# A change to a kernel

A Trainium2 kernel in raw Bass. Each change is traced through the code before it is run; then its result is given, and at the end why.

## The inputs

From the reference program:

~~~python
D_MODEL = 1024
BATCH = 1
SEQ = 512
DEPTH = 2
CHUNK = 64
EPS = 1e-6
PLE_DIM = 256
D_FF = 2816
FFN_RES = 0.5
N_EVEN = (DEPTH + 1) // 2
N_ODD = DEPTH // 2
GLA_HEADS = 4
GLA_V = D_MODEL // 2
GLA_DV = GLA_V // GLA_HEADS
GLA_QK = GLA_V // 2
GLA_DK = GLA_QK // GLA_HEADS
GLA_RANK = 16
GLA_GATE_TEMP = 16.0
LRU_WIDTH = D_MODEL // 2
LRU_BLOCKS = 8
LRU_BW = LRU_WIDTH // LRU_BLOCKS
CONV_W = 4
LRU_C = 8.0
MIX0_SPLITS = [int(c) for c in np.cumsum([GLA_QK, GLA_QK, GLA_V, GLA_V, GLA_RANK, LRU_WIDTH])]
MIX0_COLS = 2 * GLA_QK + 2 * GLA_V + GLA_RANK + 2 * LRU_WIDTH
MIX0_OUT = GLA_V + LRU_WIDTH
HG_DK = 128
HG_HEADS = D_MODEL // HG_DK
HG_DV = 128
HG_K = HG_HEADS * HG_DK
HG_V = HG_HEADS * HG_DV
MIX1_SPLITS = [HG_K, 2 * HG_K, 2 * HG_K + HG_V]
MIX1_COLS = 2 * HG_K + 2 * HG_V
MLA_HEADS = 8
QK_NOPE_DIM = 64
QK_ROPE_DIM = 32
V_HEAD_DIM = 64
Q_LORA_RANK = 256
KV_LORA_RANK = 128
QK_HEAD_DIM = QK_NOPE_DIM + QK_ROPE_DIM
D_ATTN = MLA_HEADS * V_HEAD_DIM
def setup_inputs(seed=0):
    out = dict(first_inputs(seed))
    for name, value in second_inputs(seed + 1).items():
        if name != "x":
            out[name + "_2"] = value
    return out
def setup_inputs(seed=0):
    import zlib
    import numpy as np
    out = dict(_drawn_inputs(seed))
    spreads = {}
    factors = {'ple_norm': 4.833,
     'gla_gate_bias': 3.187,
     'gla_head_norm': 2.734,
     'lru_conv_b': 2.976,
     'lru_ba': 8.0,
     'lru_bx': 8.0,
     'hgrn_lb_logits': 8.0,
     'hgrn_head_norm': 2.746,
     'norm2_w_2': 2.731,
     'b_ada_2': 3.376,
     'q_a_norm_w_2': 8.0,
     'kv_a_norm_w_2': 8.0,
     'q_nope_norm_w_2': 8.0,
     'q_pe_norm_w_2': 8.0,
     'k_nope_norm_w_2': 8.0,
     'k_pe_norm_w_2': 8.0,
     'conv_b_2': 8.0,
     'd_skip_2': 3.068,
     'ssd_norm_w_2': 4.032}
    for name, (base, spread) in spreads.items():
        noise = np.random.default_rng([zlib.crc32(name.encode()), seed]).standard_normal(out[name].shape)
        drawn = base * np.exp(spread * noise) if base else spread * noise
        out[name] = __import__('jax').numpy.asarray(drawn.astype(out[name].dtype))
    for name, factor in factors.items():
        out[name] = (out[name] * factor).astype(out[name].dtype)
    return out
~~~

## The kernel

This version passes the check below. Parts that the changes do not touch are left out, as marked.

~~~python
import numpy as np
from contextlib import ExitStack
import concourse.bass as bass
from concourse import mybir
F32 = mybir.dt.float32
F32R = mybir.dt.float32r
I32 = mybir.dt.int32
ALU = mybir.AluOpType
ACT = mybir.ActivationFunctionType
AX = mybir.AxisListType
MUL, ADD, SUB, MAX, MIN = ALU.mult, ALU.add, ALU.subtract, ALU.max, ALU.min
D, S, NF, FT, EPS = 1024, 512, 2816, 22, 1e-6
# ... lines 13 to 44 left out
    def own(self):
        if self.prev is not None:
            self.wait_ge(*self.prev)
# ... lines 48 to 62 left out
    def f(self, out, in_, func, **kw):
        return self.issue(lambda e: e.activation(out, in_, func, **kw))
# ... lines 65 to 111 left out
DEFERRED = ("ffn", "mix0", "mix1", "ple")
# ... lines 113 to 116 left out
def build(nc, I, out):
    with ExitStack() as ctx:
# ... lines 119 to 167 left out
        one = small[:, 55:56]
# ... lines 169 to 174 left out
        sm = small[:, 120:160]
# ... lines 176 to 190 left out
        lo_part, x_new, summed, worked = signal("lo_part"), signal("x_new"), signal("summed"), signal("worked")
# ... lines 192 to 375 left out
        def pe_program(e):
# ... lines 377 to 379 left out
            def step(g):
                if g in ada_due:
# ... lines 382 to 384 left out
                    pe.mm(b[:, 0:1], adab[:, 0:128], one)
                    pe.mm(b[:, 1:2], adab[:, 128:256], one).then_inc(formed, ("ada", i))
# ... lines 387 to 413 left out
            def product(s, name, ah, al, key, keep=False):
                g = G_of[(s, *name)]
                if g in begun:
                    banks.drop((s, *name))
                    return
                step(g)
                b = banks.take((s, *name), True, freed(s, name))
                hi, lo = weights(g)
                kt = hi.shape[1]
                for k in range(kt):
                    operand(key, k)
                    done = pe.three(b[:, :], hi[:, k, :], lo[:, k, :], ah[:, k, :], al[:, k, :], k == 0, k == kt - 1)
                done.then_inc(used, g)
                pe.advance()
                if not keep:
                    banks.drop((s, *name))
# ... lines 430 to 474 left out
            def entered(s):
# ... lines 476 to 495 left out
                pe.mm(row[:, 0:424], one.to_broadcast([128, 128]), adab[:, 0:424]).then_inc(formed, (s, "row"))
# ... lines 497 to 499 left out
            def opened(s, names):
# ... lines 501 to 506 left out
                for k in range(8):
# ... lines 508 to 520 left out
                    if k == 3:
                        b = banks.take((s, "c"))
                        pe.wait_ge(worked, (s, "shift"))
                        pe.mm(b[:, 0:1], adab[:, 0:128], one)
                        pe.mm(b[:, 1:2], adab[:, 128:256], one).then_inc(formed, (s, "c"))
# ... lines 526 to 814 left out
            def mix2(s, nxt):
# ... lines 816 to 929 left out
                def states():
# ... lines 931 to 947 left out
                    pe.mm(b[:, 0:32], one.to_broadcast([128, 128]), sq[0][:, 0:32]).then_inc(formed, (s, "ends"))
# ... lines 949 to 1034 left out
                    along((s, "al", 0), sm[:, 0:4])
# ... lines 1036 to 1071 left out
                along((s, "al", 1), sm[:, 4:8])
# ... lines 1073 to 1110 left out
        def act_program(e):
# ... lines 1112 to 1124 left out
            def product(s, *name):
                g = G_of[(s, *name)]
                if g in begun:
                    return
                step(g)
                act.advance()
# ... lines 1131 to 1284 left out
            def ple(s, nxt):
                normed = norm_tile if nxt[0] in DEFERRED else gained
                for k in range(8):
                    product(s, "gate", k)
                    if k == 7:
                        for t in range(2):
                            normed(nxt, t)
# ... lines 1292 to 1295 left out
                normed(nxt, 2)
                squares(nxt, 7)
                normed(nxt, 3)
                if nxt[0] == "final":
                    step(G_of[(normed_by(nxt), "T", 0)])
                for t in range(4, 8):
                    normed(nxt, t)
# ... lines 1303 to 1309 left out
            def mix0(s, nxt):
                Gc = sm[:, 0:16].rearrange("p (j c) -> p j c", j=2)
# ... lines 1312 to 1315 left out
                def decay():
# ... lines 1317 to 1322 left out
                    act.f(w2, w2, ACT.Exp, scale=-1.0).then_inc(curved, (s, "exp"))
# ... lines 1324 to 1327 left out
                    for j in range(2):
                        act.wait_ge(worked, (s, "scan", 1))
                        act.f(Gc[:, j, :], A(16 + j).rearrange("p (c n) -> p c n", n=64)[:, :, 63], ACT.Exp,
# ... lines 1331 to 1333 left out
                    act.f(w2, w2, ACT.Exp, scale=1 / 16).then_inc(curved, (s, "dec"))
# ... lines 1335 to 1343 left out
                def lru():
# ... lines 1345 to 1351 left out
                    def decays(t0):
                        for t in (t0, t0 + 1):
# ... lines 1354 to 1356 left out
                            act.f(A(ga[t]), A(30 + t), ACT.Exp, scale=clam[:, t:t + 1]).then_inc(curved, (s, "a", t))
# ... lines 1358 to 1420 left out
            def mix1(s, nxt):
                Gc = ar[:, 43, 0:64].rearrange("p (h c) -> p h c", h=8)
                def decay(g):
# ... lines 1424 to 1431 left out
                    act.f(w4, w4, ACT.Exp, scale=-1.0).then_inc(curved, (s, "e1", g))
# ... lines 1433 to 1442 left out
                    act.f(w4, w4, ACT.Exp, scale=-1.0).then_inc(curved, (s, "e2", g))
# ... lines 1444 to 1448 left out
                    for t in ts:
                        act.wait_ge(worked, (s, "scan", ts[3]))
                        act.f(Gc[:, t, :], A(16 + t).rearrange("p (c n) -> p c n", n=64)[:, :, 63], ACT.Exp).then_inc(curved, (s, "gc", t))
                    yield 1
                    act.wait_ge(worked, (s, "rest", ts[3]))
                    act.f(w4, w4, ACT.Exp).then_inc(curved, (s, "dec", g))
# ... lines 1455 to 1498 left out
            def mix2(s, nxt):
# ... lines 1500 to 1525 left out
                act.f(w8[32:40, :], w8[32:40, :], ACT.Exp, scale=-1.0).then_inc(curved, (s, "dexp"))
# ... lines 1527 to 1585 left out
                def scores(hd):
                    m = t8[hd % 3]
                    for q in (0, 2, 3, 1):
# ... lines 1589 to 1595 left out
                        e = act.f(P(hd, q), b[:, o:o + 128 * q + 128], ACT.Exp, bias=m[:, q:q + 1], scale=-1.0, accum_out=m[:, 4 + q:5 + q])
# ... lines 1597 to 1605 left out
                        if hd > 1:
                            act.wait_ge(formed, (s, "val", hd - 2))
                        act.f(PT(hd, k), ps(key)[:, 0:512 - 128 * k], ACT.Copy).then_inc(left(key), key)
                def states():
                    als = T1[0][:, 64:160]
                    al = als[:, 0:32].rearrange("p (b h) -> p b h", b=4)
                    cd = als[:, 32:64].rearrange("p (b h) -> p b h", b=4)
                    de = als[:, 64:96].rearrange("p (b h) -> p b h", b=4)
                    nacs = T1[0][:, 32:64].rearrange("p (b h) -> p b h", b=4)
                    xd = [sp[:, 4 + i, :] for i in range(4)]
                    Bt = [sp[:, 8, :], sp[:, 9, :]]
                    E2 = [T3[1][:, :], sp[:, 13, :]]
                    def turned(t):
                        act.wait_ge(formed, (s, "xt", t))
                        act.f(Bt[t - 4], ps((s, "xt", t))[:, :], ACT.Copy).then_inc(left((s, "xt", t)), (s, "xt", t))
                    def weigh(t):
                        for hd in (2 * t, 2 * t + 1):
                            key = (s, "w", hd)
                            act.wait_ge(formed, key)
                            act.wait_ge(formed, (s, "y", t - 2) if t > 1 else (s, "sn", 2))
                            W = xd[hd % 4].rearrange(tok4, b=4)
                            for c in range(4):
                                w = act.f(W[:, c, :], ps(key)[:, 128 * c:128 * c + 128], ACT.Exp, bias=nacs[:, c, hd:hd + 1], scale=-1.0)
                                w.then_inc(*((curved, (s, "we", hd, c)) if c < 3 else (left(key), key)))
                        act.wait_ge(formed, (s, "e", t))
                        if t > 1:
                            act.wait_ge(*((formed, (s, "ys", 1)) if t == 3 else (worked, (s, "y01"))))
                        act.f(E2[t % 2], ps((s, "e", t))[:, :], ACT.Exp, scale=-1.0).then_inc(left((s, "e", t)), (s, "e", t))
                    def frames(t):
                        act.wait_ge(worked, (s, "yg", t))
                        act.f(E2[t % 2], A(16 + t), ACT.Square).then_inc(squared, (s, "y", t))
                    act.wait_ge(worked, (s, "de"))
                    act.f(cd, al, ACT.Exp, scale=-1.0).then_inc(curved, (s, "cd"))
                    act.f(de, de, ACT.Exp).then_inc(curved, (s, "de"))
                    yield 1
                    turned(4)
                    turned(5)
                    act.wait_ge(worked, (s, "ad"))
                    act.wait_ge(used, G_of[(s, "z", 3)])
                    act.f(hl[:, 6, :], A(43), ACT.Copy).then_inc(hi_part, (s, "ad"))
                    yield 1
                    yield 1
                    yield 1
                    weigh(0)
                    yield 1
                    weigh(1)
                    yield 1
                    frames(0)
                    yield 1
                    frames(1)
                    weigh(2)
                    yield 1
                    weigh(3)
                    yield 1
                    frames(2)
                    yield 1
                    frames(3)
                    yield 1
                ssd = states()
                fill = iter(BETWEEN)
                def between():
                    name = next(fill, None)
                    if name is None:
                        next(ssd, 0)
                    elif name[0] == "xb":
                        convolved(name[1])
                    elif name == ("z", 2):
                        gate(2)
                    else:
                        act.wait_ge(worked, (s, "conv", 7))
                        for i in range(2):
                            act.f(A(16 + 4 * i, 4), A(16 + 4 * i, 4), ACT.Silu).then_inc(curved, (s, "xb", i))
# ... lines 1678 to 1683 stand in the diff
                for hd in range(10):
                    if hd < 8:
                        scores(hd)
                    if hd < 7:
                        heads_turned(hd + 1)
                    between()
                    if 0 < hd < 9:
                        turn(hd - 1)
                    between()
                while next(ssd, 0):
                    pass
                for k in (0, 4, 1, 5, 2, 3, 6, 7):
                    j = k % 4
                    if k < 4:
                        act.wait_ge(formed, (s, "cat", j))
                        part((s, "c", j), ps((s, "cat", j))[:, :], ch[:, j, :])
                    else:
                        act.wait_ge(*(left_of((s, "al", j // 2)) if j % 2 else (worked, (s, "yn", j))))
                        part((s, "c", k), A(16 + j), ch[:, k, :])
                begin(s, [("out", 0), ("out", 1)])
                out_product(s, nxt, True)
            def constants():
                act.wait_ge(left("vt12"), "vt12")
                act.f(c_act, cols("c", 0, 8), ACT.Silu).then_inc(curved, "c_act")
                yield 1
                a0, a1, a2 = (t8[i][:, 0:4] for i in range(3))
                act.f(a0, cols("lru_lambda", 0, 4), ACT.Abs).then_inc(curved, "lam0")
                act.own()
                act.f(a1, a0, ACT.Exp, scale=-1.0).then_inc(curved, "lam1")
                act.own()
                act.f(a2, a1, ACT.Ln, bias=1.0).then_inc(curved, "lam2")
                yield 1
                act.wait_ge(worked, "lb in")
                act.f(t8[1], t8[1], ACT.Exp).then_inc(curved, "lb0")
                act.f(t8[2], t8[2], ACT.Exp).then_inc(curved, "lb1")
                yield 1
                yield 1
                act.wait_ge(worked, "onelb")
                act.f(lnlb, t8[5], ACT.Ln).then_inc(curved, "lnlb")
                act.f(ln1lb, onelb, ACT.Ln).then_inc(curved, "ln1lb")
                act.f(acol[32:40, :], cols("a_log", 0, 2)[32:40, :], ACT.Exp).then_inc(curved, "a_exp")
                yield 1
                yield 1
                yield 1
                act.wait_ge(worked, "angle")
                act.f(turns[:, 1, :, :], angle, ACT.Sin).then_inc(curved, "sin")
                act.f(turns[:, 0, :, :], angle, ACT.Sin, scale=0.5).then_inc(curved, "half")
                act.own()
                act.f(turns[:, 0, :, :], turns[:, 0, :, :], ACT.Square).then_inc(curved, "half2")
                yield 1
            act.wait_ge(pooled, "ident")
            act.f(identr[:, :], ident0, ACT.Copy).then_inc(curved, "ident")
            act.wait_ge(pooled, "v0")
            vectors(act, 0)
            act.wait_ge(pooled, "above")
            act.f(above[:, :], above0, ACT.Copy).then_inc(curved, "above")
            for t in (1, 3, 5, 7):
                act.wait_ge(formed, ("xin", t))
                act.f(x[:, t, :], ps(("xin", t))[:, :], ACT.Copy).then_inc(curved, ("xin", t))
            act.wait_ge(left("vt0"), "vt0")
            step(-2)
            for t in range(8):
                after(STAGES[0], t)
                if t == 0:
                    step(-1)
            con = constants()
            enter(STAGES[0])
            act.beside(con)
            for i, s in enumerate(STAGES):
                if i == 1:
                    act.finish(con)
                {"ffn": ffn, "ffn2": ffn, "mix0": mix0, "mix1": mix1, "mix2": mix2, "ple": ple, "final": final}[s[0]](s, NEXT[s])
        def dve_program(e):
# ... lines 1757 to 1806 left out
            def product(s, *name):
                g = G_of[(s, *name)]
                if g in begun:
                    return
                step(g)
                dve.advance()
# ... lines 1813 to 2003 left out
            def ple(s, nxt):
# ... lines 2005 to 2021 left out
                normed = norm_tile if nxt[0] in DEFERRED else gained
# ... lines 2023 to 2035 left out
                normed(nxt, 0)
                normed(nxt, 1)
                add(7)
                for t in (2, 3):
                    normed(nxt, t)
# ... lines 2041 to 2045 left out
                for t in range(4, 8):
                    normed(nxt, t)
# ... lines 2048 to 2051 left out
            def rescaled(t):
                s = ("final",)
                dve.wait_ge(*left_of(("al", s)))
                dve.stt(x[:, t, :], x[:, t, :], col("final_norm", t), R[:, :], MUL, MUL).then_inc(x_new, (s, t))
# ... lines 2056 to 2079 left out
            def mix0(s, nxt):
                cm = A(13)
                Gc = sm[:, 0:16].rearrange("p (j c) -> p j c", j=2)
# ... lines 2083 to 2176 left out
                def frames(j):
                    for q in range(2):
                        c = slice(16 + 8 * j + 4 * q, 20 + 8 * j + 4 * q)
                        dve.wait_ge(squared, (s, "o", j, q))
                        dve.rsum(sm[:, c], sq[q][:, :].rearrange(tok4, b=4)).then_inc(worked, (s, "osum", j, q))
                    c = slice(16 + 8 * j, 24 + 8 * j)
                    dve.own()
                    dve.ts(sm[:, c], sm[:, c], 1 / 128, MUL, s2=EPS, op1=ADD).then_inc(worked, (s, "ov", j))
                def scaled(j):
                    dst = A(22 + 2 * j, 2).rearrange("p a (i q n) -> p a i q n", i=2, q=2)
                    for q in range(2):
                        k = (s, "o", j, q)
                        r = sm[:, 16 + 8 * j + 4 * q:20 + 8 * j + 4 * q].rearrange("p (a i) -> p a i", a=2)
# ... lines 2190 to 2240 left out
            def mix1(s, nxt):
# ... lines 2242 to 2313 left out
                def frames(j):
                    for q in range(2):
                        c = slice(8 * j + 4 * q, 8 * j + 4 * q + 4)
                        dve.wait_ge(squared, (s, "o", j, q))
                        dve.rsum(sm[:, c], T1[q][:, :].rearrange(tok4, b=4)).then_inc(worked, (s, "osum", j, q))
                    c = slice(8 * j, 8 * j + 8)
                    dve.own()
                    dve.ts(sm[:, c], sm[:, c], 1 / 128, MUL, s2=EPS, op1=ADD).then_inc(worked, (s, "om", j))
                def scaled(j):
                    for q in range(2):
                        k = (s, "o", j, q)
                        r = sm[:, 8 * j + 4 * q:8 * j + 4 * q + 4].unsqueeze(2).to_broadcast([128, 4, 128])
                        dve.wait_ge(pooled, (s, "or", j))
                        dve.tt(A(24 + 2 * j + q).rearrange(tok4, b=4), ps(k)[:, :].rearrange(tok4, b=4), r, MUL).then_inc(left(k), k)
                def turn(*heads):
                    for hd in heads:
                        k = (s, "tt", hd)
                        dve.wait_ge(formed, k)
                        dve.wait_ge(curved, (s, "g", hd))
                        dve.stt(A(16 + hd), ps(k)[:, :], col("hgrn_head_norm"), A(8 + hd), MUL, MUL).then_inc(left(k), k)
                        part((s, "c", hd), A(16 + hd), ch[:, hd, :], cl[:, hd, :]).then_inc(lo_part, (s, "c", hd))
                def gate(t):
                    product(s, "g", t)
                    scaled_out(s, ("g", t), A(8 + t))
                states(0)
                gate(0)
                frames(0)
                states(1)
                gate(1)
                scaled(0)
                frames(1)
                states(2)
                gate(2)
                scaled(1)
                frames(2)
                states(3)
                gate(3)
                scaled(2)
                frames(3)
                gate(4)
                scaled(3)
                gate(5)
                turn(0, 1, 2, 3)
                gate(6)
                turn(4, 5)
                gate(7)
                turn(6, 7)
                begin(s, [("out", 0), ("out", 1)])
                out_product(s, nxt, rest=True)
            def mix2(s, nxt):
                l = s[1]
                SC = 96.0 ** -0.5
                Tt, Kt = A(4, 4), A(34, 4)
                Qt = ar[:, 28:34, :].rearrange("p a n -> p (a n)").rearrange("p (b n) -> p b n", b=4)
                Qs = ar[:, 18:24, :].rearrange("p a n -> p (a n)").rearrange("p (b n) -> p b n", b=4)
                st, em, m8 = A(38)[:, 0:12], A(38)[:, 12:20], A(38)[:, 20:28]
                ss, rs = A(38)[:, 64:160], A(38)[:, 160:256]
                signed = A(3)[:, 0:128]
                kq = t8[3][:, 0:1]
                dt, ad, w8 = sq[1], A(43), acc
                cm = sq[0][:, :]
                TKt = T1[0][:, 0:64].rearrange("p (a b h) -> p a b h", a=2, b=4)
                for i in range(2):
                    w = rowv[:, 16 + 64 * i + 32 * l:48 + 64 * i + 32 * l]
                    for j, (a, n, f) in enumerate(((0, 32, 1.0), (16, 16, -1.0), (0, 16, 1.0))):
                        c = 64 * i + (0, 32, 48)[j]
                        dve.ts(signed[:, c:c + n], w[:, a:a + n], f * (-SC if i else 1.0), MUL).then_inc(worked, (s, "signed", i, j))
                dve.stt(kq, col("q_nope", l), -SC, col("k_nope", l), MUL, MUL).then_inc(worked, (s, "kq"))
                root = rtok if l else r2
                dve.wait_ge(pooled, ("rtok", s) if l else ("r2", ("final",)))
                dve.wait_ge(*left_of((s, "row")))
                for t in range(4):
                    k = (s, "T", "tok", 0, t)
                    dve.wait_ge(used, G_of[(s, "T", 3)])
                    dve.stt(Tt[:, t, 0:424], ps(k)[:, 0:424], root[:, t:t + 1], A(12)[:, 0:424], MUL, ADD).then_inc(left(k), k)
                def conv_from(t):
                    dve.wait_ge(*left_of((s, "xb", t)))
                    conv((s, "conv", t), A(16 + t), T3[t % 2][:, :], lambda j: col("conv_w", 32 * l + 8 * j + t), col("conv_b", 8 * l + t))
                def convolved(t):
# ... lines 2393 to 2401 stand in the diff
                    dve.stt(cl[:, c, :], ps((s, "tt", c))[:, :], scale, ch[:, c, :].bitcast(F32), MUL, SUB).then_inc(lo_part, (s, "a", c))
                Ts = A(24, 4)
                dve.wait_ge(squared, (s, "T"))
                for i, (a, n) in enumerate(((0, 256), (256, 128), (384, 32))):
                    dve.rsum(st[:, 4 * i:4 * i + 4], Ts[:, :, a:a + n]).then_inc(worked, (s, "tsum") if i == 2 else (s, "tsum", i))
                dve.own()
                dve.ts(m8[:, 0:4], st[:, 4:8], 1 / 128, MUL, s2=EPS, op1=ADD).then_inc(worked, (s, "m8", 0))
                dve.ts(m8[:, 4:8], st[:, 8:12], 1 / 32, MUL, s2=EPS, op1=ADD).then_inc(worked, (s, "m8"))
                dve.ts(em[:, 0:4], st[:, 0:4], EPS / 256, MUL, s2=EPS * EPS, op1=ADD).then_inc(worked, (s, "em", 0))
                dve.ts(em[:, 4:8], st[:, 4:8], EPS / 128, MUL, s2=EPS * EPS, op1=ADD).then_inc(worked, (s, "em"))
                k = (s, "dt")
                dve.wait_ge(curved, (s, "dabs"))
                dve.ts(dt[32:40, :], ps(k)[32:40, :], col("dt_bias", l)[32:40, :], ADD, s2=0.0, op1=MAX).then_inc(left(k), k)
                product(s, "xb", 1)
                step(G_of[(s, "kv")])
                for k in range(4):
                    dve.wait_ge(formed, (s, "kn", k))
                    dve.copy(Kt[:, k, :], ps((s, "kn", k))[:, :]).then_inc(left((s, "kn", k)), (s, "kn", k))
                conv_from(1)
                if l == 0:
                    for t in range(4, 8):
                        rescaled(t)
                step(G_of[(s, "qu", 0)])
                def by_head(a, n, sd):
                    return a.rearrange("p b (h n) -> p b h n", n=n)[:, :, 4 * sd:4 * sd + 4, :]
                def stats(a, sd, i):
                    return a[:, 48 * sd + 16 * i:48 * sd + 16 * i + 16].rearrange("p (b h) -> p b h", b=4)
                def over(sd, i, e, n):
                    r = stats(ss, sd, i)
                    dve.own()
                    return dve.stt(r, r, 1 / n, e.unsqueeze(2).to_broadcast([128, 4, 4]), MUL, ADD)
                def sums(sd):
                    dve.wait_ge(squared, (s, "q", sd))
                    q = Qs.rearrange("p b (h n) -> p b h n", n=96)[:, :, 4 * sd:4 * sd + 4, :]
                    for i, (a, n) in ((1, (0, 64)), (2, (64, 32))):
                        dve.rsum(stats(ss, sd, i), q[:, :, :, a:a + n]).then_inc(worked, (s, "qsum", sd, i))
                    over(sd, 1, em[:, 0:4], 64).then_inc(worked, (s, "ss", sd, 1))
                    over(sd, 2, em[:, 0:4], 32).then_inc(worked, (s, "ss", sd))
                def normed(sd):
                    c = slice(48 * sd, 48 * sd + 48)
                    dve.wait_ge(curved, (s, "root", sd))
                    dve.recip(rs[:, c], ss[:, c]).then_inc(worked, (s, "rs", sd))
                    pe = by_head(Qt, 96, sd)[:, :, :, 64:96]
                    t2 = A(14, 2).rearrange("p a n -> p (a n)").rearrange("p (b h n) -> p b h n", b=4, n=32)[:, :, 4 * sd:4 * sd + 4, :]
                    CW, SW = (A(38)[:, a:a + 128].rearrange(tok4, b=4).unsqueeze(2).to_broadcast([128, 4, 4, 32]) for a in (256, 384))
                    dve.own()
                    dve.tt(pe, pe, stats(rs, sd, 2).unsqueeze(3).to_broadcast([128, 4, 4, 32]), MUL).then_inc(worked, (s, "qpn", sd))
                    dve.own()
                    dve.wait_ge(pooled, (s, "kpe"))
                    for h in range(2):
                        dve.tt(t2[:, :, :, 16 * h:16 * h + 16], pe[:, :, :, 16 - 16 * h:32 - 16 * h], SW[:, :, :, 16 * h:16 * h + 16],
                               MUL).then_inc(worked, (s, "qps", sd, h))
                    dve.own()
                    dve.tt(pe, pe, CW, MUL).then_inc(worked, (s, "qpc", sd))
                    dve.own()
                    dve.tt(pe, pe, t2, ADD).then_inc(worked, (s, "qpe", sd))
                def normed_nope(sd):
                    q, kn = by_head(Qt, 96, sd)[:, :, :, 0:64], by_head(Kt, 64, sd)
                    dve.wait_ge(worked, (s, "rs", sd))
                    dve.tt(q, q, stats(rs, sd, 1).unsqueeze(3).to_broadcast([128, 4, 4, 64]), MUL).then_inc(worked, (s, "qn", sd))
                    dve.tt(kn, kn, stats(rs, sd, 0).unsqueeze(3).to_broadcast([128, 4, 4, 64]), MUL).then_inc(worked, (s, "qkn", sd))
                dve.wait_ge(squared, (s, "k"))
                for sd in range(2):
                    dve.rsum(stats(ss, sd, 0), by_head(A(24, 4), 64, sd)).then_inc(worked, (s, "ksum") if sd else (s, "ksum", 0))
                for sd in range(2):
                    over(sd, 0, em[:, 4:8], 64).then_inc(worked, (s, "ssk", sd))
                step(G_of[(s, "qu", 1)])
                sums(0)
                for k in range(4):
                    if k < 3:
                        dve.wait_ge(formed, (s, "qu", 1, k))
                    else:
                        dve.wait_ge(used, G_of[(s, "qu", 1)])
                    dve.copy(Qt[:, k, 384:768], ps((s, "qu", 1, k))[:, 0:384]).then_inc(left((s, "qu", 1, k)), (s, "qu", 1, k))
                step(G_of[(s, "z", 0)])
                normed(0)
# ... lines 2478 to 2489 stand in the diff
                    for q in (0, 2, 3, 1):
                        b = ps((s, "sc", hd, 0 if q == 2 else q))
                        o = 128 if q == 2 else 0
                        dve.wait_ge(formed, (s, "sc", hd, q or 2))
                        if hd > 2:
                            dve.wait_ge(*left_of((s, "sc", hd - 3, 1)))
                        dve.rmin(m[:, q:q + 1], b[:, o:o + 128 * q + 128]).then_inc(worked, (s, "min", hd, q))
                def turn(hd):
                    m = t8[hd % 3]
                    key = (s, "pt", hd, 1)
                    dve.wait_ge(*left_of((s, "sc", hd, 1)))
                    dve.recip(m[:, 4:8], m[:, 4:8]).then_inc(worked, (s, "share", hd))
                    dve.wait_ge(formed, (s, "pt", hd, 3))
                    if hd > 1:
                        dve.wait_ge(formed, (s, "val", hd - 2))
                    dve.copy(PT(hd, 1), ps(key)[:, :]).then_inc(left(key), key)
                def values(hd):
                    m = t8[hd % 3]
                    key = (s, "val", hd)
                    dve.wait_ge(formed, key)
                    dve.wait_ge(worked, (s, "share", hd))
                    dve.tt(A(12, 4)[:, :, 64 * hd:64 * hd + 64], ps(key)[:, 0:256].rearrange(tok4, b=4),
                           m[:, 4:8].unsqueeze(2).to_broadcast([128, 4, 64]), MUL).then_inc(left(key), key)
                def states():
                    als = T1[0][:, 64:160]
                    al = als[:, 0:32].rearrange("p (b h) -> p b h", b=4)
                    cd = als[:, 32:64].rearrange("p (b h) -> p b h", b=4)
                    de = als[:, 64:96].rearrange("p (b h) -> p b h", b=4)
                    xt = sp[:, 0:4, :]
                    xd = [sp[:, 4 + i, :] for i in range(4)]
                    xd4 = sp[:, 4:8, :]
                    PV = [None, sp[:, 10, :], sp[:, 11, :], sp[:, 12, :]]
                    E2 = [T3[1][:, :], sp[:, 13, :]]
                    Gm = [acc[:, :], sq[0][:, :]]
                    def turned(t):
                        k = (s, "xt", t)
                        o = xt[:, :, 128 * t:128 * t + 128].rearrange("p b (h n) -> p b h n", h=2)
                        dve.wait_ge(formed, k)
                        dve.tt(o, ps(k)[:, :].rearrange("p (b h n) -> p b h n", b=4, h=2),
                               TKt[:, 0, :, 2 * t:2 * t + 2].unsqueeze(3).to_broadcast([128, 4, 2, 64]), MUL).then_inc(left(k), k)
                    def decayed(t):
                        heads4 = "p b (h n) -> p b h n"
                        c = slice(128 * t, 128 * t + 128)
                        dve.wait_ge(*left_of((s, "xt", t)))
                        dve.wait_ge(curved, (s, "de"))
                        dve.tt(xd4[:, :, c].rearrange(heads4, h=2), xt[:, :, c].rearrange(heads4, h=2),
                               de[:, :, 2 * t:2 * t + 2].unsqueeze(3).to_broadcast([128, 4, 2, 64]), MUL).then_inc(worked, (s, "xd", t))
                    def state(c):
                        k = (s, "sn", c)
                        if c == 0:
                            dve.wait_ge(formed, k)
                            dve.copy(PV[1], ps(k)[:, :]).then_inc(left(k), k)
                            return
                        dve.wait_ge(*left_of((s, "sn", c - 1)))
                        dve.wait_ge(curved, (s, "cd"))
                        dve.tt(PV[c + 1].rearrange("p (h n) -> p h n", h=8), PV[c].rearrange("p (h n) -> p h n", h=8),
                               cd[:, c, :].unsqueeze(2).to_broadcast([128, 8, 64]), MUL).then_inc(worked, (s, "pv", c))
                        dve.own()
                        dve.wait_ge(formed, k)
                        dve.tt(PV[c + 1], PV[c + 1], ps(k)[:, :], ADD).then_inc(left(k), k)
                    def weigh(t):
                        for hd in (2 * t, 2 * t + 1):
                            dve.wait_ge(*left_of((s, "w", hd)))
                            dve.wait_ge(*left_of((s, "gm", hd // 4)))
                            dve.tt(xd[hd % 4], xd[hd % 4], Gm[hd // 4], MUL).then_inc(worked, (s, "W", hd))
                    def frames(t):
                        y, E = A(16 + t), E2[t % 2]
                        dve.wait_ge(formed, (s, "y2", t))
                        dve.wait_ge(*left_of((s, "e", t)))
                        dve.tt(E[:, 128:S], E[:, 128:S], ps((s, "y2", t))[:, 128:S], MUL).then_inc(left((s, "y2", t)), (s, "y2", t))
                        dve.wait_ge(formed, (s, "y", t))
# ... lines 2561 to 2563 left out
                        dve.tt(y[:, 128:S], y[:, 128:S], E[:, 128:S], ADD).then_inc(worked, (s, "y0", t))
                        dve.own()
                        dve.wait_ge(curved, (s, "z"))
                        dve.tt(y, y, A(24 + t), MUL).then_inc(worked, (s, "yg", t))
                    dve.wait_ge(formed, (s, "dtk"))
                    dve.copy(T1[0][:, 0:64], ps((s, "dtk"))[:, 0:64]).then_inc(left((s, "dtk")), (s, "dtk"))
                    dve.wait_ge(formed, (s, "ends"))
                    dve.copy(al, ps((s, "ends"))[:, 0:32].rearrange("p (h b) -> p b h", b=4)).then_inc(left((s, "ends")), (s, "ends"))
                    dve.own()
                    dve.tt(de, TKt[:, 1], al, SUB).then_inc(worked, (s, "de"))
                    for c in range(3):
                        turned(c)
                    yield 1
                    turned(3)
                    for t in range(3):
                        decayed(t)
                    yield 1
                    for g in range(2):
                        k = (s, "gm", g)
                        dve.wait_ge(formed, k)
                        dve.copy(Gm[g], ps(k)[:, :]).then_inc(left(k), k)
                    decayed(3)
                    dve.wait_ge(hi_part, (s, "ad"))
                    dve.tt(hl[:, 7, :], ad, hl[:, 6, :].bitcast(F32), SUB).then_inc(lo_part, (s, "ad"))
                    dve.wait_ge(pooled, (s, "X3"))
                    shares(X3, 64).then_inc(worked, (s, "X3"))
                    yield 1
                    for c in range(3):
                        state(c)
                    yield 1
                    weigh(0)
                    yield 1
                    weigh(1)
                    yield 1
                    frames(0)
                    yield 1
                    frames(1)
                    dve.wait_ge(squared, (s, "y", 1))
                    dve.tt(E2[1], E2[0], E2[1], ADD).then_inc(worked, (s, "y01"))
                    weigh(2)
                    yield 1
                    weigh(3)
                    yield 1
                    k = (s, "ystat", 0)
                    dve.wait_ge(formed, (s, "ys", 1))
                    dve.ts(sm[:, 0:4], ps(k)[:, 4:8], D / 256, MUL, s2=EPS, op1=ADD).then_inc(left(k), k)
                    frames(2)
                    yield 1
                    frames(3)
                    yield 1
                    yield 1
                    scaled(0)
                    scaled(1)
                    yield 1
                    k = (s, "ystat", 1)
                    dve.wait_ge(formed, (s, "ys", 3))
                    dve.ts(sm[:, 8:16], ps(k)[:, 0:8], D / 256, MUL, s2=EPS / 2, op1=ADD).then_inc(left(k), k)
                    dve.own()
                    dve.tt(sm[:, 4:8], sm[:, 8:12], sm[:, 12:16], ADD).then_inc(worked, (s, "v8"))
                    yield 1
                def scaled(t):
                    k = (s, "al", t // 2)
                    y = A(16 + t)
                    dve.wait_ge(formed, k)
                    dve.wait_ge(squared, (s, "y", t))
                    o = dve.stt(y, y, col("ssd_norm", 4 * l + t), ps(k)[:, :], MUL, MUL)
                    o.then_inc(*((left(k), k) if t % 2 else (worked, (s, "yn", t))))
                ssd = states()
                fill = iter(BETWEEN)
                def between():
                    name = next(fill, None)
# ... lines 2635 to 2653 stand in the diff
                        dve.own()
# ... lines 2655 to 2660 stand in the diff
                for hd in range(10):
                    if hd < 8:
                        scores(hd)
                    if hd < 7:
                        heads_turned(hd + 1)
                    between()
                    if 0 < hd < 9:
                        turn(hd - 1)
                    between()
                    if hd > 1:
                        values(hd - 2)
                while next(ssd, 0):
                    pass
                for k in (0, 4, 1, 5, 2, 3, 6, 7):
                    j = k % 4
                    if k < 4:
                        dve.wait_ge(formed, (s, "cat", j))
                        part((s, "c", j), ps((s, "cat", j))[:, :], ch[:, j, :], cl[:, j, :]).then_inc(lo_part, (s, "c", j))
                    else:
                        if j > 1:
                            scaled(j)
                        dve.wait_ge(formed, (s, "cat", 3))
                        part((s, "c", k), A(16 + j), ch[:, k, :], cl[:, k, :]).then_inc(lo_part, (s, "c", k))
                begin(s, [("out", 0), ("out", 1)])
                out_product(s, nxt, lambda t: mod[:, 48 * l + 16 + t:48 * l + 17 + t], True)
            def constants():
                dve.wait_ge(formed, "vt12")
                dve.copy(VT[:, 32:384], ps("vt12")[:, 32:384]).then_inc(left("vt12"), "vt12")
                yield 1
                dve.own()
                dve.wait_ge(curved, "lam2")
                dve.stt(t8[3][:, 0:4], cols("lru_lambda", 0, 4), 0.0, t8[2][:, 0:4], MIN, SUB).then_inc(worked, "lam3")
                dve.own()
                dve.ts(clam, t8[3][:, 0:4], 8.0, MUL).then_inc(worked, "clam")
                yield 1
                l0, l1 = cols("hgrn_lb_logits", 0, 8), cols("hgrn_lb_logits", 8, 8)
                dve.own()
                dve.tt(t8[0], l0, l1, MAX).then_inc(worked, "lb max")
                dve.own()
                dve.tt(t8[1], l0, t8[0], SUB).then_inc(worked, "lb in0")
                dve.tt(t8[2], l1, t8[0], SUB).then_inc(worked, "lb in")
                yield 1
                dve.wait_ge(curved, "lb1")
                dve.tt(t8[3], t8[1], t8[2], ADD).then_inc(worked, "lb sum")
                dve.own()
                dve.recip(t8[4], t8[3]).then_inc(worked, "lb rec")
                dve.own()
                dve.tt(t8[1], t8[1], t8[4], MUL).then_inc(worked, "lb p0")
                dve.tt(t8[2], t8[2], t8[4], MUL).then_inc(worked, "lb p1")
                dve.own()
                dve.tt(t8[3], t8[1], t8[2], ADD).then_inc(worked, "lb c")
                dve.own()
                dve.tt(t8[5], t8[3], t8[1], SUB).then_inc(worked, "lb")
                dve.own()
                dve.ts(onelb, t8[5], -1.0, MUL, s2=1.0, op1=ADD).then_inc(worked, "onelb")
                yield 1
                dve.wait_ge(curved, "a_exp")
                dve.tt(dif, ln1lb, lnlb, SUB).then_inc(worked, "dif")
                shares(ar[:, 43, :], 64).then_inc(worked, "skip rows")
                yield 1
                yield 1
                dve.wait_ge(formed, "skip")
                dve.copy(dskip, ps("skip")[:, 0:8]).then_inc(left("skip"), "skip")
                magic = 1.5 * 2.0 ** 23
                c1 = 6.28125
                c2 = 2029 / 2.0 ** 20
                c3 = float(np.float32(2 * np.pi - c1 - c2))
                top = float(np.float32(3.1415925))
                pos, nt = A(41)[:, 0:4], A(41)[:, 80:144].rearrange("p (b n) -> p b n", b=4)
                dve.wait_ge(misc_in, "rows")
                dve.copy(pos, A(41)[:, 4:8].bitcast(I32)).then_inc(worked, "a0")
# ... lines 2732 to 2765 left out
        def pool_program(e):
# ... lines 2767 to 2786 left out
            then(pool.set(one, 1.0), "consts")
# ... lines 2788 to 2811 left out
            def mix0(s, nxt):
# ... lines 2813 to 2821 left out
                for j in range(2):
                    r = sm[:, 16 + 8 * j:24 + 8 * j]
# ... lines 2824 to 2826 left out
            def mix1(s, nxt):
                pool.wait_ge(formed, ("tm", s))
                chunk_mask(sq[1][:, :], 64, (s, "cm"))
                for j in range(4):
                    r = sm[:, 8 * j:8 * j + 8]
# ... lines 2832 to 2834 left out
            def mix2(s, nxt):
# ... lines 2836 to 2866 left out
                power(sm[:, 0:4], sm[:, 0:4], 4, (s, "v8", 0))
                pool.wait_ge(worked, (s, "v8"))
                power(sm[:, 4:8], sm[:, 4:8], 4, (s, "v8", 1))
# ... lines 2870 to 2941 left out
~~~

## The check

Each version is built for the chip and then run in the instruction-level simulator with its race detector on. The run must end, and the outputs must be finite and agree with the reference within bounds. A version can fail by a data race, a semaphore race, a deadlock, NaN or inf, wrong values, a read of memory that it has not written, or a refusal by the build. The simulator fills memory that was never written with NaN and refuses most reads of bytes that still belong to an earlier tile.

## Change 1, to the kernel above

~~~diff
--- before.py
+++ after.py
@@ -1678,6 +1678,7 @@
                         gate(3)
                         act.own()
                         act.f(A(24, 4), A(24, 4), ACT.Silu).then_inc(curved, (s, "z"))
+                        act.f(sm[:, 38:39], one, ACT.Exp)
                 convolved(2)
                 heads_turned(0)
                 convolved(3)
@@ -2393,9 +2394,6 @@
                     product(s, "xb", t)
                     conv_from(t)
                 convolved(0)
-                if l == 0:
-                    for t in range(4):
-                        rescaled(t)
                 for c in (2, 0, 1):
                     scale = col("q_a", 2 * l + c) if c < 2 else col("kv_a", l)
                     dve.wait_ge(hi_part, (s, "a", c))
@@ -2478,12 +2476,17 @@
                 normed_nope(0)
                 product(s, "z", 1)
                 sums(1)
+                if l == 0:
+                    for t in range(4):
+                        rescaled(t)
                 product(s, "xb", 2)
                 def PT(hd, k):
                     return A((0, 9)[hd % 2] + 1)
                 def heads_turned(hd):
                     Q = A(3) if hd % 2 else R[:, :]
                     dve.wait_ge(formed, (s, "qt", hd))
+                    if hd == 0:
+                        dve.own()
                     dve.copy(Q[0:96, :], ps((s, "qt", hd))[0:96, :]).then_inc(left((s, "qt", hd)), (s, "qt", hd))
                 def scores(hd):
                     m = t8[hd % 3]
@@ -2635,19 +2638,13 @@
                     if name is None:
                         next(ssd, 0)
                         return
-                    product(s, *name)
                     i = BETWEEN.index(name)
-                    if i < 5:
-                        conv_from(3 + i)
-                    if i == 3:
-                        normed(1)
-                    if i == 4:
-                        normed_nope(1)
-                    if i == 5:
+                    if i == 2:
                         dve.wait_ge(curved, (s, "dln"))
                         dve.tt(dt[32:40, :], dt[32:40, :], w8[32:40, :], ADD).then_inc(worked, (s, "dt"))
                         dve.own()
                         dve.ts(w8[32:40, :], dt[32:40, :], acol[32:40, l:l + 1], MUL).then_inc(worked, (s, "adt"))
+                    if i == 4:
                         dve.own()
                         dve.wait_ge(pooled, (s, "cm"))
                         dve.scan(ad[32:40, :], cm[32:40, :], w8[32:40, :]).then_inc(worked, (s, "ad"))
@@ -2655,6 +2652,13 @@
                         dve.tt(cm[:, 0:32].rearrange("p (h b) -> p h b", b=4),
                                ad.rearrange(tok4, b=4)[:, :, 127].unsqueeze(1).to_broadcast([128, 8, 4]),
                                ident[:, 32:40].unsqueeze(2).to_broadcast([128, 8, 4]), MUL).then_inc(worked, (s, "ends"))
+                    product(s, *name)
+                    if i < 5:
+                        conv_from(3 + i)
+                    if i == 3:
+                        normed(1)
+                    if i == 4:
+                        normed_nope(1)
                 heads_turned(0)
                 conv_from(2)
                 product(s, "xb", 3)
~~~

### Trace

1. The diff by hunk.
   - ACT, mix2: adds `act.f(sm[:, 38:39], one, ACT.Exp)` with no increment, after the `(s, "z")` Silu.
   - DVE, mix2, l = 0: removes `rescaled(0..3)` after `convolved(0)`.
   - DVE: puts `rescaled(0..3)` after `sums(1)`, and adds `dve.own()` before the copy of `heads_turned(0)` into R.
   - DVE `between()`: moves dt and adt from i = 5 to i = 2 (sq[1], acc). Moves scan and ends from i = 5 to i = 4 (A(43), sq[0]). Both now stand before `product`, and the convs and `normed(1)` keep their trips.

2. Is the new Exp legal and unshared? `one` is `small[:, 55:56]`, set on Pool as "consts". The output is column 158 of `small`, through `sm = small[:, 120:160]`. Printed users of `sm` stop at column 31: mix0 takes 0:32, mix1 takes 0:32 and mix2 takes 0:16. An fp32 [128, 1] SBUF operand suits ACT. The value is e, finite, and no printed line reads it.

3. Does the absent increment break `act.own()`? `own` waits on `self.prev`, whose update is left out. If `prev` follows the last increment, the Exp leaves it at `(s, "z")`, already issued. No printed reader needs the Exp result. In layer 1 the same column is written again on ACT, whose queue the Trainium skill (PSUM) calls strict FIFO, with many awaited instructions between the two. No fault is shown here.

4. Is R intact at the new `rescaled(0..3)`? Each call reads `R[:, :]` after `left_of(("al", s))`. The order is now rescaled(4..7), qu copies, `normed(0)`, `sums(1)`, rescaled(0..3), then `heads_turned(0)`. Printed DVE writes in that stretch go to Qt (28 to 33), Kt (34 to 37), A(38) and A(14, 2), plus x in `rescaled` itself. None is R. The printed overwrite is `Q = A(3) if hd % 2 else R[:, :]` in `heads_turned(0)`. Whether ACT or Pool uses R in left-out lines cannot be settled.

5. Can the `heads_turned(0)` copy overwrite R while rescaled(3) still reads it? Only `product(s, "xb", 2)` is called between them. Then `if hd == 0: dve.own()` waits for the most recent DVE increment, either `(s, 3)` on `x_new` or a later one from `step`. Either covers the read. The added line closes it.

6. `x_new` increments for final now come in the order 4, 5, 6, 7, 0, 1, 2, 3. Does a wait take the wrong count? Waits name a key, and PE code names keys incremented by programs written after it, so counts belong to keys and not to a written constant. A left-out wait on `("final", 7)` meant for all eight would now pass early; none is printed. The next printed DVE stage to update the residual is `out_product`, at the end of mix2, behind all eight on the same queue and behind many `own` waits.

7. BETWEEN by hand. `conv_from(3 + i)` for i < 5 gives convs 3 to 7, and trips run two per hd: hd 0 takes i = 0, 1; hd 1 takes 2, 3; hd 2 takes 4, 5. So dt moves from hd 2 to hd 1, and the scan moves up by one trip.

8. Are dt's inputs ready at i = 2, and can the wait deadlock? dt rows 32:40 were written before `product(s, "xb", 1)`. w8 comes from ACT, with "dexp" issued long before its head loop. The "dln" line is left out, but the printed ACT `between()` holds no such instruction apart from its omitted tail, and ACT's `states()` holds none. A cycle would need "dln" behind a result of DVE trip 2 or later; no line shows that. sq[1] and acc were already live through trips 2 to 5 in the old order, so nothing new is exposed to an overwrite before dt is formed.

9. After i = 2, does anything spoil w8 before the scan? `Gm[0] = acc` and `Gm[1] = sq[0]` are written in `states()`, reached only after BETWEEN ends. From trip 2 to the scan the printed DVE lines write A(21), A(22), A(3), Qt, A(14, 2), A(38), `t8` columns and PT. The scan then has `dve.own()` and the wait for `(s, "cm")`.

10. At i = 4, is A(43) free one trip early? Printed PT is A(1) or A(10), Kt ends at 37 and the statistics are in A(38). The `ends` read spans all partitions of `ad`, so rows outside 32:40 must already be finite; who fills them is left out, and the guard is the same `(s, "cm")`. The scan reads cm before `ends` overwrites cm[:, 0:32], and the `dve.own()` between them remains.

11. Do `normed_nope(1)` or the convs lose an order? conv 7 still precedes `normed_nope(1)`, which waits on `(s, "rs", 1)` from trip 3. Head 4 is turned at hd = 3, after trip 4. PE's ends matmul takes sq[0] after the keyed "ends" increment, which only comes earlier.

12. The riskiest new access is the later read of R, with the copy of head 0 right behind it; `if hd == 0: dve.own()` closes it. The residue is unseen use of R or A(43), or an unseen wait leaning on increment order. No fault follows from the printed lines, so a pass is forecast.

Verdict before the run: it passes the check (chance of passing: 77 in 100).

### Result

The version passed the check. It also gave the right result on a Trainium2 chip.

## Why change 1 passed

A near version failed with a data race:

~~~text
RaceCondition: Single-core race (core 0)
WRITE(R_74) without proper synchronization with prior op READ(R_74) which is DVE instruction #1810, but this WRITE is only synchronized with DVE instructions through #1806.
Prior Instruction I-24228 : DVE TensorScalarPtr out=[dt.float32@x_49_set+1536:[[4096, 128], [1, 512]]] in=[dt.float32@x_49_set+1536:[[4096, 128], [1, 512]], dt.float32@VT_67_set+67:[[384, 128], [1, 1]], dt.float32@R_74_set:[[512, 128], [1, 512]]] op0=AluOpType.mult reverse0=False op1=AluOpType.mult reverse1=False apply_transpose=False is_tensor_scalar_addr=False is_scalar_tensor_tensor=True is_tensor_tensor_scan=False negate_second_output=False  update:S[x_new]++1
[cut]
~~~

From that version to this one:

~~~diff
--- before.py
+++ after.py
@@ -2486,4 +2486,6 @@
                     Q = A(3) if hd % 2 else R[:, :]
                     dve.wait_ge(formed, (s, "qt", hd))
+                    if hd == 0:
+                        dve.own()
                     dve.copy(Q[0:96, :], ps((s, "qt", hd))[0:96, :]).then_inc(left((s, "qt", hd)), (s, "qt", hd))
                 def scores(hd):
~~~

The weakest place is the reuse of R. `rescaled(t)` reads it through `R[:, :], MUL, MUL`. The change puts `rescaled(0)` to `rescaled(3)` after `sums(1)`, with only `product(s, "xb", 2)` between them and `heads_turned(0)`, which copies into `R[:, :]`.

Before the change, `rescaled(7)` was followed by `over(...)`, whose `dve.own()` waits on earlier DVE work long before head 0 is copied.

The near version has the moved calls without the added wait. Its message gives READ(R_74) by DVE #1810, an `x_new` update at x offset 1536. That is 3 × 512, so it is `rescaled(3)`. The write was synchronized only through #1806. The visible part does not name the writer; it is likely the `heads_turned(0)` copy, because the only added lines stand before it and the version then passes. `if hd == 0: dve.own()` makes that copy wait for the latest DVE increment.

The deciding rule is the message's: a DVE write over an operand that an earlier DVE instruction reads needs synchronization, and issue order is not accepted. The Trainium skill (VectorE) warns about same-engine read after write. This version also gave the right result on a chip; the near version on a chip is not run.

The trace in hindsight. The forecast was right. Step 5 decided it: it asked whether the head 0 copy could overtake the read by `rescaled(3)` and closed that with the added `dve.own()`, the very pair of lines the near version's failure points to.

Step 8 errs in one detail: it speaks of an omitted tail of the ACT `between()`, while that tail (`gate(3)`, `act.own()` and the `(s, "z")` Silu) stands in the diff and holds no "dln" either. Recounted: column 120 + 38 = 158, `conv_from(3 + i)` gives 3 to 7, and trips 2 and 4 fall at hd 1 and hd 2.

Steps 3, 4, 6, 8 and 10 leaned on left-out lines: the upkeep of `prev`, other users of R, key-based counts, the place of "dln", and the use of A(43). The pass settles these for the checker. Step 6's view of how keys become counts was an inference.

To carry over. When a read of a shared buffer is moved later on an engine, find the next write to that buffer on the same engine and the completion wait between the two, since waits that covered the old position may now stand before the read.
